# A change to a kernel

A Trainium2 kernel in Tile. Each change is traced through the code before it is run; then its result is given, and at the end why.

## The inputs

From the reference program:

~~~python
D_MODEL = 2048
BATCH = 1
SEQ = 512
DEPTH = 2
CHUNK = 64
Q_BLOCK = 128
N_A = DEPTH // 2
N_B = DEPTH - N_A
RWKV_HEAD = 64
RWKV_HEADS = D_MODEL // RWKV_HEAD
DECAY_LORA = max(32, int(round(1.8 * D_MODEL ** 0.5 / 32)) * 32)
AAA_LORA = max(32, int(round(1.8 * D_MODEL ** 0.5 / 32)) * 32)
GN_EPS = 64e-5
DIFF_HEADS = D_MODEL // 256
DIFF_HEAD_DIM = D_MODEL // DIFF_HEADS // 2
SUBLN_EPS = 1e-5
DEEPNORM_ALPHA = (2.0 * DEPTH) ** 0.25
DEEPNORM_BETA = (8.0 * DEPTH) ** -0.25
LN_EPS = 1e-5
kernel_name = "yoco_rwkv7_diffattn_deepnorm"
_drawn_inputs = setup_inputs
def setup_inputs(seed: int = 0) -> dict:
    key = jax.random.key(seed)
    ks = jax.random.split(key, 32)
    C, H, N, dh = D_MODEL, RWKV_HEADS, RWKV_HEAD, DIFF_HEAD_DIM
    f32 = jnp.float32
    nrm = lambda k, shape, s: jax.random.normal(k, shape, f32) * s
    return {
        "x": jax.random.normal(ks[0], (BATCH, SEQ, C), f32),
        "a_mu_proj": jax.random.uniform(ks[1], (N_A, 4, C), f32),
        "a_mu_lora": jax.random.uniform(ks[2], (N_A, 2, C), f32),
        "a_w_in": nrm(ks[3], (N_A, 4, C, C), C ** -0.5),
        "a_w0": jax.random.uniform(ks[4], (N_A, C), f32, -6.0, 0.0),
        "a_w1": nrm(ks[5], (N_A, C, DECAY_LORA), C ** -0.5),
        "a_w2": nrm(ks[6], (N_A, DECAY_LORA, C), 0.1 * DECAY_LORA ** -0.5),
        "a_a0": nrm(ks[7], (N_A, C), 0.5),
        "a_a1": nrm(ks[8], (N_A, C, AAA_LORA), C ** -0.5),
        "a_a2": nrm(ks[9], (N_A, AAA_LORA, C), 0.3 * AAA_LORA ** -0.5),
        "a_k_k": 0.85 + nrm(ks[10], (N_A, C), 0.05),
        "a_k_a": 1.0 + nrm(ks[11], (N_A, C), 0.05),
        "a_r_k": -0.04 + nrm(ks[12], (N_A, H, N), 0.1),
        "a_gn_g": 1.0 + nrm(ks[13], (N_A, C), 0.05),
        "a_gn_b": nrm(ks[14], (N_A, C), 0.01),
        "a_w_out": nrm(ks[15], (N_A, C, C), C ** -0.5 * DEEPNORM_BETA),
        "w_k_shared": nrm(ks[16], (C, C), C ** -0.5),
        "w_v_shared": nrm(ks[17], (C, C), C ** -0.5),
        "b_w_qg": nrm(ks[18], (N_B, C, 2 * C), C ** -0.5),
        "b_lambda": nrm(ks[19], (N_B, 4, dh), 0.1),
        "b_subln_g": 1.0 + nrm(ks[20], (N_B, 2 * dh), 0.05),
        "b_w_out": nrm(ks[21], (N_B, C, C), C ** -0.5 * DEEPNORM_BETA),
        "ln_g": 1.0 + nrm(ks[22], (DEPTH, C), 0.05),
        "ln_b": nrm(ks[23], (DEPTH, C), 0.01),
    }
def setup_inputs(seed=0):
    import zlib
    import numpy as np
    out = dict(_drawn_inputs(seed))
    spreads = {}
    factors = {'a_mu_lora': 5.817,
     'a_w1': 8.0,
     'a_w2': 8.0,
     'a_a1': 2.852,
     'a_a2': 2.835,
     'a_k_k': 7.453,
     'a_k_a': 6.206,
     'a_gn_g': 6.546,
     'a_gn_b': 25.435,
     'b_lambda': 8.0,
     'b_subln_g': 8.0,
     'ln_b': 3.693}
    for name, (base, spread) in spreads.items():
        noise = np.random.default_rng([zlib.crc32(name.encode()), seed]).standard_normal(out[name].shape)
        drawn = base * np.exp(spread * noise) if base else spread * noise
        out[name] = __import__('jax').numpy.asarray(drawn.astype(out[name].dtype))
    for name, factor in factors.items():
        out[name] = (out[name] * factor).astype(out[name].dtype)
    return out
~~~

## The kernel

This version passes the check below.

~~~python
import math
from contextlib import ExitStack
import numpy as np
import concourse.bass as bass
import concourse.tile as tile
from concourse import mybir
from concourse._compat import with_exitstack
F32 = mybir.dt.float32
F32R = mybir.dt.float32r
I32 = mybir.dt.int32
AF = mybir.ActivationFunctionType
ALU = mybir.AluOpType
AX = mybir.AxisListType
PSUM = bass.MemoryType.PSUM
DRAM = bass.MemoryType.DRAM
P = 128
C = 2048
T = 512
NT = C // P
HALF = 8
L = 64
NCH = T // L
NPAIR = NT
GRP = 4
LORA = 96
K0 = math.exp(-0.5)
ALPHA = (2.0 * 2) ** 0.25
LN_EPS = 1e-5
GN_EPS = 64e-5
SUBLN_EPS = 1e-5
NH = 8
WL = 3
DH = 128
SCALE = DH ** -0.5
LAM_INIT = 0.8 - 0.6 * math.exp(-0.3 * 1)
RSQRT_SEED = float(0x5F1FFFF9)
RS_C = -0.703952253 * 0.375
C_ID, C_ONE, C_OB, C_CEN, C_LE, C_LT, C_HS, C_SC, C_DIST = 0, 128, 256, 384, 512, 576, 640, 642, 1154
N_DIST = 128 + 256 + 384 + 512
N_CONST = C_DIST + N_DIST
VECS = ["mu0", "mu1", "mu2", "mu3", "ml0", "ml1", "w0", "a0", "kk", "ka", "rk", "gg", "gb", "lg0", "lg1", "lb0", "lb1"]
def const_table():
    t = np.zeros((P, N_CONST), np.float32)
    i = np.arange(P)
    same = (i[:, None] // L == i[None, :] // L).astype(np.float32)
    t[:, C_ID:C_ID + P] = np.eye(P)
    t[:, C_ONE:C_ONE + P] = 1.0
    t[:, C_OB:C_OB + P] = same
    t[:, C_CEN:C_CEN + P] = np.eye(P) - same / L
    j = (i % L)[:, None]
    s = np.arange(L)[None, :]
    t[:, C_LE:C_LE + L] = j <= s
    t[:, C_LT:C_LT + L] = j < s
    t[:, C_HS] = i < L
    t[:, C_HS + 1] = i >= L
    t[:, C_SC:C_SC + T] = (np.arange(T) % L != 0)[None, :]
    o = C_DIST
    for b in range(4):
        n = (b + 1) * P
        tq = b * P + i[:, None]
        tk = np.arange(n)[None, :]
        d = np.abs(tq - tk).astype(np.float32)
        d[(tk // L) > (tq // L)] = 1e30
        t[:, o:o + n] = d
        o += n
    return t
class Fill:
    def __init__(self):
        self.t, self.jobs = 0, []
    def add(self, job, delay=0):
        self.jobs.append([self.t + delay, job])
    def tick(self):
        self.t += 1
        for j in list(self.jobs):
            if j[0] <= self.t:
                try:
                    j[0] = self.t + next(j[1])
                except StopIteration:
                    self.jobs.remove(j)
    def drain(self):
        while self.jobs:
            self.tick()
@with_exitstack
def trunk(ctx, tc, xT, wts, vecs, w1, a1, wa2, lamb, subg, consts, outT):
    nc = tc.nc
    V, S, G = nc.vector, nc.scalar, nc.gpsimd
    fill = Fill()
    def mm(*args, **kw):
        tc.keep_in_program_order(nc.tensor.matmul(*args, **kw))
    def transpose(*args):
        tc.keep_in_program_order(nc.tensor.transpose(*args))
    def dma(dst, src):
        tc.keep_in_program_order(nc.sync.dma_start(dst, src))
    def dma_x(dst, src):
        tc.keep_in_program_order(G.dma_start(dst, src))
    const = ctx.enter_context(tc.tile_pool(name="const", bufs=1))
    dram = ctx.enter_context(tc.tile_pool(name="dram", bufs=1, space=DRAM))
    wp = ctx.enter_context(tc.tile_pool(name="wp", bufs=2))
    xa = ctx.enter_context(tc.tile_pool(name="xa", bufs=NT))
    ps_mm = ctx.enter_context(tc.tile_pool(name="ps_mm", bufs=2, space=PSUM))
    cst = const.tile([P, C_SC], F32, name="cst")
    ident = cst[:, C_ID:C_ID + P]
    ones = cst[:, C_ONE:C_ONE + P]
    onesb = cst[:, C_OB:C_OB + P]
    cen = cst[:, C_CEN:C_CEN + P]
    m_le = cst[:, C_LE:C_LE + L]
    m_lt = cst[:, C_LT:C_LT + L]
    hsel = cst[:, C_HS:C_HS + 2]
    vec = const.tile([P, len(VECS), NT], F32, name="vec")
    dma(vec, vecs)
    def vcol(name, m):
        k = VECS.index(name)
        return vec[:, k, m:m + 1]
    omu = const.tile([P, 6, NT], F32, name="omu")
    V.tensor_scalar(omu, vec[:, 0:6], -1.0, 1.0, ALU.mult, ALU.add)
    der = const.tile([P, 4, NT], F32, name="der")
    V.tensor_scalar_mul(der[:, 0], vec[:, VECS.index("w0")], 0.5)
    V.tensor_scalar_mul(der[:, 1], vec[:, VECS.index("a0")], 0.5)
    V.tensor_scalar_mul(der[:, 2], vec[:, VECS.index("ka")], 0.5)
    V.tensor_scalar(der[:, 3], vec[:, VECS.index("ka")], -0.5, 1.0, ALU.mult, ALU.add)
    blocks = [(wts[f"in{i}"], m) for i in range(4) for m in range(NT)] + [(wts["oa"], m) for m in range(NT)]
    order = []
    for h in range(NH):
        order += [(h, kind, e) for kind in ("kvqg" if h < NH - 2 else "kvq") for e in range(2)]
    order += [(h, "g", e) for h in (NH - 2, NH - 1) for e in range(2)]
    blocks += [(wts[kind], 2 * h + e) for h, kind, e in order]
    blocks += [(wts["ob"], m) for m in range(NT)]
    paired = [i * NT for i in range(4)] + [5 * NT]
    QT = 4
    quarters = []
    for b in range(len(blocks)):
        if b in paired:
            quarters += [(b + e, q) for q in range(4) for e in range(2)]
        elif b - 1 not in paired:
            quarters += [(b, q) for q in range(4)]
    halves = [(b, q // 2) for b, q in quarters if q % 2 == 0]
    raws, wparts, place = {}, {}, {bq: i for i, bq in enumerate(quarters)}
    loaded = [0]
    def w_load():
        if loaded[0] < len(halves):
            b, hf = halves[loaded[0]]
            loaded[0] += 1
            w, m = blocks[b]
            raws[b, hf] = wp.tile([P, HALF, P], F32, tag="wraw", name="wraw", bufs=WL)
            dma(raws[b, hf], w[m, :, hf * HALF:(hf + 1) * HALF, :])
    def w_split(i):
        if i < len(quarters):
            b, q = quarters[i]
            k = q % 2 * QT
            raw = raws[b, q // 2][:, k:k + QT]
            hi = wp.tile([P, QT, P], F32R, tag="whi", name="whi", bufs=3)
            lo = wp.tile([P, QT, P], F32R, tag="wlo", name="wlo", bufs=3)
            S.copy(hi, raw)
            V.tensor_sub(lo, raw, hi.bitcast(F32))
            wparts[b, q] = (hi, lo)
            if q % 2:
                w_load()
    at = [0]
    def step(ps, b, kt, xparts):
        k = kt % QT
        if k == 0:
            w_split(place[b, kt // QT] + 2)
        hi, lo = wparts[b, kt // QT]
        xh, xl = xparts[kt]
        mm(ps, lhsT=hi[:, k, :], rhs=xh, start=(kt == 0), stop=False)
        mm(ps, lhsT=hi[:, k, :], rhs=xl, start=False, stop=False)
        mm(ps, lhsT=lo[:, k, :], rhs=xh, start=False, stop=(kt == NT - 1))
    def product(xparts, after=None):
        ps = ps_mm.tile([P, T], F32, tag="mm", name="mm")
        for kt in range(NT):
            step(ps, at[0], kt, xparts)
            if after is not None:
                after(kt)
            fill.tick()
        at[0] += 1
        return ps
    def products(xparts, n, begin, end, make=None, after=None):
        first = 0
        if at[0] in paired:
            pss = [ps_mm.tile([P, T], F32, tag="mm", name="mm") for _ in range(2)]
            for e in range(2):
                begin(e)
            for kt in range(NT + 1):
                if make is not None:
                    make()
                if kt < NT:
                    step(pss[0], at[0], kt, xparts)
                    fill.tick()
                if kt == NT - 1:
                    end(0, pss[0])
                if kt:
                    step(pss[1], at[0] + 1, kt - 1, xparts)
                    fill.tick()
            end(1, pss[1])
            at[0] += 2
            first = 2
        for p in range(first, n):
            begin(p)
            end(p, product(xparts, after if p == n - 1 else None))
    def split(src, pool):
        hi = pool.tile([P, T], F32R, tag="xh", name="xh")
        lo = pool.tile([P, T], F32R, tag="xl", name="xl")
        S.copy(hi, src)
        V.tensor_sub(lo, src, hi.bitcast(F32))
        return hi, lo
    def rsqrt(src, pool, shape, tag, bufs=2, act=False):
        def t(n):
            return pool.tile(shape, F32, tag=tag + n, name="nr" + n, bufs=bufs)
        def square(dst, y, scale):
            if act:
                S.activation(dst, y, AF.Square, scale=scale)
            else:
                V.scalar_tensor_tensor(dst, y, scale * scale, y, ALU.mult, ALU.mult)
        y, u = t("y"), t("u")
        V.tensor_scalar(y.bitcast(I32), src.bitcast(I32), -0.5, RSQRT_SEED, ALU.mult, ALU.add)
        square(u, y, 1.0)
        V.tensor_mul(u, u, src)
        V.scalar_tensor_tensor(y, u, -2.38924456, y, ALU.add, ALU.mult)
        square(u, y, 0.703952253)
        V.tensor_mul(u, u, src)
        V.scalar_tensor_tensor(u, u, -10.0 / 3.0, u, ALU.add, ALU.mult)
        V.scalar_tensor_tensor(y, u, 5.0, y, ALU.add, ALU.mult)
        return y
    def x_tile(m, first=False):
        xt = pm.tile([P, T + 1], F32, tag="xin", name="xin", bufs=3)
        (dma if first else dma_x)(xt, xT[m])
        return xt
    def mix(xt, i, m, on_pool):
        sc, mu = omu[:, i, m:m + 1], vec[:, i, m:m + 1]
        xp = xt[:, 0:T]
        t = pm.tile([P, T], F32, tag="xm", name="xm", bufs=3)
        S.mul(t, xt[:, 1:T + 1], sc)
        if on_pool:
            G.tensor_scalar(xp, xp, mu, 0.0, ALU.mult, ALU.add)
            G.tensor_add(t, t, xp)
        else:
            V.scalar_tensor_tensor(t, xp, mu, t, ALU.mult, ALU.add)
        return t
    class Mixed:
        def __init__(self, i):
            self.i, self.parts, self.x = i, [], []
        def make(self):
            m = len(self.parts)
            while len(self.x) < min(m + 4, NT):
                self.x.append(x_tile(len(self.x), self.i == 0 and len(self.x) < 3))
            lo = xa.tile([P, T], F32R, tag="xl", name="xl")
            hi = xa.tile([P, T], F32R, tag="xh", name="xh")
            raw = mix(self.x[m], self.i, m, m % 3 == 2)
            S.copy(hi, raw)
            V.tensor_sub(lo, raw, hi.bitcast(F32))
            self.parts.append((hi, lo))
        def early(self, kt):
            if kt % 2 == 0:
                self.make()
        def late(self):
            if len(self.parts) < NT:
                self.make()
    def dtile(name, shape):
        return dram.tile(shape, F32, name=name)
    def dtiles(name, shape):
        return [dtile(f"{name}{p}", shape) for p in range(NPAIR)]
    d_r, d_y = (dtiles(n, [P, T]) for n in ("d_r", "d_y"))
    d_ar = dtiles("d_ar", [P, 2, T])
    d_be = dtiles("d_be", [P, NCH, P])
    d_kz = dtiles("d_kz", [P, 2 * T + NCH])
    d_rb = dtiles("d_rb", [P, NCH, L])
    NSYS = GRP * 2 * NCH
    H2 = L // 2
    d_at = [dtile(f"d_at{g}", [NSYS, L, L]) for g in range(NPAIR // GRP)]
    d_x = [dtile(f"d_x{g}", [NSYS, L, L]) for g in range(NPAIR // GRP)]
    d_xt = [dtile(f"d_xt{g}", [NSYS, H2, H2]) for g in range(NPAIR // GRP)]
    lo_, hi_ = slice(0, L), slice(L, P)
    HEADS = ((0, lo_), (1, hi_))
    done = set()
    def until(*keys):
        while not all(k in done for k in keys):
            yield 1
    def ch(t):
        return t.rearrange("p (c t) -> p c t", t=L)
    def over(m, shape):
        return m.rearrange("p (o t) -> p o t", o=1).broadcast_to(shape)
    ctxM = ExitStack()
    pm = ctxM.enter_context(tc.tile_pool(name="pm", bufs=1))
    ctx1 = ExitStack()
    p1 = ctx1.enter_context(tc.tile_pool(name="p1", bufs=1))
    ps_b = [ctx1.enter_context(tc.tile_pool(name="ps_k", bufs=6, space=PSUM))]
    def big():
        return ps_b[0].tile([P, T], F32, tag="big", name="big")
    h_w = p1.tile([LORA, T], F32, name="h_w")
    h_a = p1.tile([LORA, T], F32, name="h_a")
    scm = p1.tile([P, T], F32, name="scm")
    ctx0 = ExitStack()
    p0 = ctx0.enter_context(tc.tile_pool(name="p0", bufs=1, side="right"))
    w2t = {}
    def load_w2(p):
        w2s = p1.tile([LORA, 2, P], F32, tag="w2s", name="w2s", bufs=2)
        dma(w2s, wa2[:, :, p * P:(p + 1) * P])
        w2t[p] = w2s
    def low_rank():
        w1s = p0.tile([P, NT, LORA], F32, name="w1s")
        a1s = p0.tile([P, NT, LORA], F32, name="a1s")
        dma(w1s, w1)
        dma(a1s, a1)
        dma(scm, consts[:, C_SC:C_SC + T])
        yield 4
        ps_w = big()
        ps_a = big()
        for m in range(NT):
            xt = x_tile(m)
            yield 4
            tw = mix(xt, 4, m, False)
            ta = mix(xt, 5, m, True)
            yield 5
            mm(ps_w[:LORA], lhsT=w1s[:, m, :], rhs=tw, start=(m == 0), stop=(m == NT - 1))
            yield 1
            mm(ps_a[:LORA], lhsT=a1s[:, m, :], rhs=ta, start=(m == 0), stop=(m == NT - 1))
        S.activation(h_w, ps_w[:LORA], AF.Tanh)
        S.copy(h_a, ps_a[:LORA])
        done.add("lora")
    def store_r(p, rs):
        yield 3
        dma(d_r[p], rs)
        done.add(("r", p))
    for j in range(WL):
        if j == 2:
            dma(cst, consts[:, :C_SC])
        w_load()
        if j == 0:
            xr = Mixed(0)
            xr.make()
    w_split(0)
    w_split(1)
    xr.make()
    xr.make()
    xk = Mixed(1)
    fill.add(low_rank(), 34)
    def begin_r(p):
        if p == NPAIR - 2:
            load_w2(0)
    def end_r(p, ps):
        rs = p0.tile([P, T], F32, tag="rs", name="rs", bufs=2)
        S.copy(rs, ps)
        fill.add(store_r(p, rs))
    products(xr.parts, NPAIR, begin_r, end_r, xr.late, xk.early)
    while "lora" not in done or ("r", NPAIR - 1) not in done:
        fill.tick()
    ctx0.close()
    ctxI = ExitStack()
    inv = ctxI.enter_context(tc.tile_pool(name="inv", bufs=1, side="right"))
    bda = inv.tile([P, 4, P], F32, name="bda")
    bdx2 = inv.tile([P, 4, P], F32, name="bdx2")
    G.memset(bda, 0.0)
    G.memset(bdx2, 0.0)
    bd1 = [p1.tile([P, NCH, P], F32, name=f"bd1{i}") for i in range(2)]
    for t_ in bd1:
        G.memset(t_, 0.0)
    def t1(name, bufs=1):
        return p1.tile([P, T], F32, tag=name, name=name, bufs=bufs)
    pre = {}
    def decay(p):
        rt = t1("rt", 2)
        dma(rt, d_r[p])
        w2s = w2t.pop(p)
        yield 2
        if p + 1 < NPAIR:
            load_w2(p + 1)
        pw = big()
        mm(pw, lhsT=w2s[:, 0], rhs=h_w, start=True, stop=True)
        sg = t1("sg")
        S.activation(sg, pw, AF.Tanh, scale=0.5, bias=der[:, 0, p:p + 1])
        V.tensor_scalar(sg, sg, 0.5, 0.5, ALU.mult, ALU.add)
        cs = t1("cs")
        V.tensor_tensor_scan(cs, scm, sg, 0.0, ALU.mult, ALU.add)
        gx = p1.tile([P, NCH, L + 1], F32, tag="gx", name="gx", bufs=2)
        G.memset(gx[:, :, 0:1], 1.0)
        S.activation(gx[:, :, 1:L + 1], ch(cs), AF.Exp, scale=-K0)
        gi = t1("gi", 2)
        S.activation(gi, cs, AF.Exp, scale=K0)
        yield 3
        pa = big()
        mm(pa, lhsT=w2s[:, 1], rhs=h_a, start=True, stop=True)
        ta = t1("ta", 2)
        S.activation(ta, pa, AF.Tanh, scale=0.5, bias=der[:, 1, p:p + 1])
        kp = t1("kp", 2)
        S.activation(kp, ta, AF.Identity, scale=der[:, 2, p:p + 1], bias=der[:, 3, p:p + 1])
        AR = p1.tile([P, 2, T], F32, tag="AR1", name="AR1", bufs=2)
        V.tensor_mul(ch(AR[:, 1]), ch(rt), gx[:, :, 1:L + 1])
        kz = p1.tile([P, 2 * T + NCH], F32, tag="kz", name="kz", bufs=2)
        V.tensor_copy(kz[:, 2 * T:], gx[:, :, L:L + 1].rearrange("p c o -> p (c o)"))
        pre[p] = (rt, gx, gi, ta, kp, AR, kz)
    def phase1(p, ks):
        rt, gx, gi, ta, kp, AR, kz = pre.pop(p)
        sq = t1("sq")
        S.activation(sq, ks, AF.Square, scale=vcol("kk", p))
        V.tensor_mul(kp, ks, kp)
        yield 2
        pn = big()
        for b in range(4):
            mm(pn[:, 2 * b:2 * b + 2], lhsT=sq[:, b * P:(b + 1) * P], rhs=hsel, start=True, stop=True)
        nv = p1.tile([P, 8], F32, tag="nv", name="nv", bufs=2)
        V.tensor_scalar_max(nv, pn[:, 0:8], 1e-24)
        rn = rsqrt(nv, p1, [P, 8], "n8")
        rb = p1.tile([P, 8, L], F32, tag="rb", name="rb")
        S.mul(rb, rn.rearrange("p (b o) -> p b o", o=1).broadcast_to([P, 8, L]), RS_C)
        V.scalar_tensor_tensor(kz[:, T:2 * T], rt, vcol("rk", p), kp, ALU.mult, ALU.mult)
        yield 5
        bd = bd1[p % 2]
        pi = big()
        for b in range(4):
            mm(pi[:, b * P:(b + 1) * P], lhsT=rb[:, 2 * b:2 * b + 2, :].rearrange("p a b -> p (a b)"), rhs=ident,
               start=True, stop=True)
        kk = t1("kkn")
        V.scalar_tensor_tensor(kk, ks, vcol("kk", p), pi, ALU.mult, ALU.mult)
        V.tensor_mul(ch(AR[:, 0]), ch(kk), gx[:, :, 0:L])
        V.scalar_tensor_tensor(kk, ta, 1.0, kk, ALU.add, ALU.mult)
        for h, r in HEADS:
            V.scalar_tensor_tensor(bd[r, :, h * L:(h + 1) * L], ch(kk[r]), 0.5, ch(gi[r]), ALU.mult, ALU.mult)
        yield 5
        V.tensor_mul(kz[:, 0:T], kp, gi)
        dma(d_ar[p], AR)
        yield 1
        ab = p1.tile([P, 2, NCH, L], F32, tag="ab", name="ab", bufs=2)
        for q in range(2):
            cq = slice(q * 4, q * 4 + 4)
            pab = big()
            for i in range(4):
                c = q * 4 + i
                mm(pab[:, i * P:(i + 1) * P], lhsT=bd[:, c, :], rhs=AR[:, :, c * L:(c + 1) * L], start=True, stop=True)
            pv = pab.rearrange("p (c two t) -> p c two t", two=2, t=L)
            S.copy(ab[:, 0, cq], pv[:, :, 0])
            V.tensor_tensor(ab[:, 1, cq], pv[:, :, 1], over(m_le, [P, 4, L]), ALU.mult)
            yield 2
        dma(d_kz[p], kz)
        dma(d_be[p], bd)
        yield 3
        dma(d_rb[p], ab[:, 1])
        g, pl = p // GRP, p % GRP
        for h, r in HEADS:
            s0 = (pl * 2 + h) * NCH
            dma(d_at[g][s0:s0 + NCH].rearrange("c j t -> j c t"), ab[r, 0])
        done.add(("p1", p))
    NS = 4
    def solve(g):
        yield from until(("p1", g * GRP + GRP - 1))
        yield 6
        z = inv.tile([P, H2, H2], F32, tag="z", name="z")
        at_ = inv.tile([P, H2, H2], F32, tag="at", name="at")
        for b in range(2):
            q = slice(b * H2, (b + 1) * H2)
            dma(at_[b * NSYS:(b + 1) * NSYS], d_at[g][:, q, q])
        G.memset(z, 0.0)
        G.memset(z.rearrange("p i c -> p (i c)")[:, 0::H2 + 1], 1.0)
        yield 6
        E = G
        for j in range(H2 - 1):
            n = j + 1
            ni = H2 - 1 - j
            tm = inv.tile([P, 256], F32, tag="tm", name="tm")
            tv = tm[:, 0:ni * n].rearrange("p (i c) -> p i c", c=n)
            E.tensor_tensor(tv, z[:, j:j + 1, 0:n].broadcast_to([P, ni, n]),
                            at_[:, j, j + 1:H2].rearrange("p (i o) -> p i o", o=1).broadcast_to([P, ni, n]), ALU.mult)
            E.tensor_tensor(z[:, j + 1:H2, 0:n], z[:, j + 1:H2, 0:n], tv, ALU.subtract)
            yield 2
        zt = inv.tile([P, H2, H2], F32, tag="at", name="zt")
        V.tensor_copy(zt[NSYS:P], z[NSYS:P].rearrange("p i c -> p c i"))
        yield 8
        for b in range(2):
            q = slice(b * H2, (b + 1) * H2)
            dma(d_x[g][:, q, q], z[b * NSYS:(b + 1) * NSYS])
        dma(d_xt[g], zt[NSYS:P])
        done.add(("inv", g))
    def join(g):
        yield from until(("inv", g))
        yield 6
        def sets(ap):
            return ap.rearrange("(e s) j t -> s j e t", s=4)
        for pl in range(GRP):
            sy = slice(pl * 16, pl * 16 + 16)
            x1r = inv.tile([P, NS, H2], F32, tag="x1r", name="x1r")
            for s4 in range(4):
                r = slice(s4 * H2, (s4 + 1) * H2)
                dma(bda[r, :, r], sets(d_at[g][sy, 0:H2, H2:L])[s4])
                dma(bdx2[r, :, r], sets(d_xt[g][sy])[s4])
                dma(x1r[r], sets(d_x[g][sy, 0:H2, 0:H2])[s4])
            yield 10
            pw = big()
            for e in range(NS):
                mm(pw[:, e * H2:(e + 1) * H2], lhsT=bda[:, e, :], rhs=x1r[:, e, :], start=True, stop=True)
            wv = inv.tile([P, NS, H2], F32, tag="wv", name="wv")
            S.copy(wv, pw[:, 0:NS * H2].rearrange("p (e c) -> p e c", c=H2))
            yield 2
            px = big()
            for e in range(NS):
                mm(px[:, e * H2:(e + 1) * H2], lhsT=bdx2[:, e, :], rhs=wv[:, e, :], start=True, stop=True)
            xv = inv.tile([P, NS, H2], F32, tag="xv", name="xv")
            S.mul(xv, px[:, 0:NS * H2].rearrange("p (e c) -> p e c", c=H2), -1.0)
            yield 3
            for s4 in range(4):
                dma(sets(d_x[g][sy, H2:L, 0:H2])[s4], xv[s4 * H2:(s4 + 1) * H2])
            done.add(("x", g * GRP + pl))
        done.add(("solve", g))
    def each_group(f):
        for g in range(NPAIR // GRP):
            yield from f(g)
    fill.add(each_group(solve))
    fill.add(each_group(join))
    xv_ = Mixed(2)
    def begin_k(p):
        fill.add(decay(p), (8, 16, 9)[p] if p < 3 else 0)
    def end_k(p, ps):
        ks = t1("ks", 2)
        S.copy(ks, ps)
        fill.add(phase1(p, ks))
    products(xk.parts, NPAIR, begin_k, end_k, xk.late, xv_.early)
    ctx2 = ExitStack()
    p2 = None
    fixed, vts, lds, sts = {}, {}, {}, {}
    def open_p2():
        nonlocal p2, ps_u, ps_y
        ctx1.close()
        p2 = ctx2.enter_context(tc.tile_pool(name="p2", bufs=2, reuse_waits="tile"))
        ps_b[0] = ctx2.enter_context(tc.tile_pool(name="ps_b", bufs=3, space=PSUM))
        ps_u = ctx2.enter_context(tc.tile_pool(name="ps_u", bufs=2, space=PSUM))
        ps_y = ctx2.enter_context(tc.tile_pool(name="ps_y", bufs=1, space=PSUM))
        for nm in ("K", "X"):
            fixed[nm] = p2.tile([P, NCH, P], F32, name=f"bd{nm}", bufs=1)
            G.memset(fixed[nm], 0.0)
        for i in range(2):
            fixed[i] = p2.tile([P, 2, NCH, P], F32, name=f"qs{i}", bufs=1)
            G.memset(fixed[i], 0.0)
    ps_u = ps_y = None
    def load_b(p):
        yield from until(("p1", p))
        B = p2.tile([P, NCH, P], F32, tag="B", name="B", bufs=1)
        dma(B, d_be[p])
        lds[p] = [B]
    def load_k(p):
        for h, r in HEADS:
            dma(fixed["K"][r, :, (1 - h) * L:(2 - h) * L], ch(d_kz[p][r, 0:T]))
        yield 0
    def load_ar(p):
        AR = p2.tile([P, 2, T], F32, tag="AR", name="AR", bufs=1)
        dma(AR, d_ar[p])
        lds[p].append(AR)
        done.add(("ar", p))
        yield 0
    def load_x(p):
        yield from until(("x", p))
        X = fixed["X"]
        g, pl = p // GRP, p % GRP
        R = p2.tile([P, NCH, 2, L], F32, tag="R", name="R", bufs=1)
        bz = p2.tile([P, T], F32, tag="bz", name="bz", bufs=1)
        gls = p2.tile([P, NCH], F32, tag="gls", name="gls", bufs=3)
        dma(R[:, :, 1, :], d_rb[p])
        dma(bz, d_kz[p][:, T:2 * T])
        dma(gls, d_kz[p][:, 2 * T:])
        for h, r in HEADS:
            s0 = (pl * 2 + h) * NCH
            m_ = h * L + H2
            dma(X[h * L:m_, :, h * L:m_], d_x[g][s0:s0 + NCH, 0:H2, 0:H2].rearrange("c i e -> i c e"))
            dma(X[m_:(h + 1) * L, :, h * L:(h + 1) * L], d_x[g][s0:s0 + NCH, H2:L].rearrange("c i e -> i c e"))
        sts[p] = dict(R=R, bz=bz, gls=gls)
        done.add(("ldx", p))
    def start_loads(p, delay=0):
        for f in (load_b, load_ar, load_x, load_k):
            fill.add(f(p), delay)
    def phase2(p):
        yield from until(("v", p), ("ar", p), ("ldx", p))
        if p >= 2:
            yield from until(("chain", p - 2))
        (B, AR), vt, st = lds.pop(p), vts.pop(p), sts[p]
        R = st["R"]
        K, X, Q = fixed["K"], fixed["X"], fixed[p % 2]
        LAR = p2.tile([P, 2, 2, NCH, L], F32, tag="LAR", name="LAR")
        W = p2.tile([P, 2, NCH, 2, L], F32, tag="W", name="W")
        for h, r in HEADS:
            dma(LAR[r, h], d_ar[p][r].rearrange("p w (c t) -> p w c t", t=L))
        G.memset(W[lo_, 0, 0, 0], 0.0)
        G.memset(W[hi_, 1, 0, 0], 0.0)
        more = p + 1 < NPAIR
        for q in range(2):
            cq = slice(q * 4, q * 4 + 4)
            pt = big()
            for i in range(4):
                transpose(pt[:, i * P:(i + 1) * P], B[:, q * 4 + i, :], ident)
            ptv = pt.rearrange("p (c t) -> p c t", t=P)
            S.copy(R[lo_, cq, 0], ptv[lo_, :, 0:L])
            S.copy(R[hi_, cq, 0], ptv[hi_, :, L:P])
            yield 1
        if more:
            fill.add(load_b(p + 1), 3)
        for q in range(2):
            cq = slice(q * 4, q * 4 + 4)
            pk = big()
            for i in range(4):
                c = q * 4 + i
                mm(pk[:, i * P:(i + 1) * P], lhsT=K[:, c, :], rhs=AR[:, :, c * L:(c + 1) * L], start=True, stop=True)
            pkv = pk.rearrange("p (c two t) -> p c two t", two=2, t=L)
            for h, r in ((0, hi_), (1, lo_)):
                for w, msk in ((0, m_lt), (1, m_le)):
                    V.tensor_tensor(LAR[r, h, w, cq], pkv[r, :, w], over(msk[r], [L, 4, L]), ALU.mult)
            yield 2
        if more:
            fill.add(load_ar(p + 1), 3)
        pt = big()
        for c in range(NCH):
            cs = slice(c * L, (c + 1) * L)
            for h, r in ((0, hi_), (1, lo_)):
                mm(pt[r, cs], lhsT=vt[:, cs], rhs=cen[:, h * L:(h + 1) * L], start=True, stop=True)
            if c % 4 == 3:
                cq = slice(c - 3, c + 1)
                ptv = pt.rearrange("p (c o t) -> p c o t", t=L, o=1)[:, cq]
                S.copy(W[hi_, 0, cq], ptv[hi_].broadcast_to([L, 4, 2, L]))
                S.copy(W[lo_, 1, cq], ptv[lo_].broadcast_to([L, 4, 2, L]))
                yield 1
        for q in range(2):
            cq = slice(q * 4, q * 4 + 4)
            pt = big()
            for i in range(4):
                transpose(pt[:, i * P:(i + 1) * P], K[:, q * 4 + i, :], ident)
            ptv = pt.rearrange("p (c t) -> p c t", t=P)
            S.copy(Q[hi_, 0, cq, 0:L], ptv[hi_, :, 0:L])
            S.copy(Q[lo_, 1, cq, 0:L], ptv[lo_, :, L:P])
            yield 1
        if more:
            fill.add(load_k(p + 1), 3)
        for q in range(2):
            cq = slice(q * 4, q * 4 + 4)
            px = big()
            for i in range(4):
                c = q * 4 + i
                mm(px[:, i * P:(i + 1) * P], lhsT=X[:, c, :], rhs=R[:, c].rearrange("p a t -> p (a t)"), start=True, stop=True)
            pxv = px.rearrange("p (c t) -> p c t", t=P)
            S.mul(Q[lo_, 0, cq], pxv[lo_], -1.0)
            S.mul(Q[hi_, 1, cq], pxv[hi_], -1.0)
            yield 1 + (q == 0)
        pb_ = big()
        mm(pb_, lhsT=onesb, rhs=st["bz"], start=True, stop=True)
        bv = p2.tile([P, T], F32, tag="bv", name="bv")
        V.tensor_mul(bv, vt, pb_)
        if more:
            fill.add(load_x(p + 1), 3)
        st.update(W=W, Q=Q, bv=bv, LAR=LAR)
        yield 1
        done.add(("p2", p))
    def phases2():
        yield 8
        for p in range(NPAIR):
            yield from phase2(p)
    def chains():
        for p in range(NPAIR):
            yield from until(("p2", p))
            yield from chain(p)
            fill.add(post(p), 1)
    def chain(p):
        st = sts[p]
        W, LAR, Q, gls = st["W"], st["LAR"], st["Q"], st["gls"]
        py = ps_y.tile([P, T], F32, tag="y", name="y")
        for c in range(NCH):
            pu = ps_u.tile([P, T], F32, tag="u", name="u")
            for h, r in HEADS:
                mm(pu[r, 0:L], lhsT=LAR[:, h, 0, c], rhs=W[:, h, c, 0], start=True, stop=True)
            with tc.high_priority():
                S.copy(W[lo_, 0, c, 1], pu[lo_, 0:L])
                V.tensor_copy(W[hi_, 1, c, 1], pu[hi_, 0:L])
            cs = slice(c * L, (c + 1) * L)
            gl = gls[:, c:c + 1]
            if c + 1 < NCH:
                nl = p2.tile([P, L], F32, tag="nl", name="nl")
                for h, r in HEADS:
                    G.tensor_scalar(nl[r], W[r, h, c, 0], gl[r], 0.0, ALU.mult, ALU.add)
            yield 1
            if c + 1 < NCH:
                pm_ = ps_u.tile([P, T], F32, tag="u", name="u")
                for h, r in HEADS:
                    mm(pm_[r, 0:L], lhsT=Q[:, h, c, 0:L], rhs=W[:, h, c, 1], start=True, stop=True)
                with tc.high_priority():
                    for h, r in HEADS:
                        V.scalar_tensor_tensor(W[r, h, c + 1, 0], pm_[r, 0:L], gl[r], nl[r], ALU.mult, ALU.add)
            for h, r in HEADS:
                mm(py[r, cs], lhsT=W[:, h, c, 0], rhs=LAR[:, h, 1, c], start=True, stop=False)
                mm(py[r, cs], lhsT=W[:, h, c, 1], rhs=Q[:, h, c, L:P], start=False, stop=True)
            yield 1
        ys = p2.tile([P, T], F32, tag="ys", name="ys", bufs=1)
        S.copy(ys, py)
        st["ys"] = ys
        y2 = p2.tile([P, T], F32, tag="y2", name="y2", bufs=1)
        S.activation(y2, py, AF.Square)
        st["y2"] = y2
        done.add(("chain", p))
    def post(p):
        st = sts.pop(p)
        ys, y2, bv = st["ys"], st["y2"], st["bv"]
        yield 1
        pv = big()
        mm(pv, lhsT=onesb, rhs=y2, start=True, stop=True)
        V.tensor_scalar(y2, pv, 1.0 / L, GN_EPS, ALU.mult, ALU.add)
        rs = rsqrt(y2, p2, [P, T], "ng", 1, True)
        V.scalar_tensor_tensor(ys, ys, RS_C, rs, ALU.mult, ALU.mult)
        V.scalar_tensor_tensor(bv, ys, vcol("gg", p), bv, ALU.mult, ALU.add)
        yield 10
        dma(d_y[p], bv)
        done.add(("y", p))
    xg = Mixed(3)
    def begin_v(p):
        if p == 2:
            while ("p1", NPAIR - 1) not in done:
                fill.tick()
            open_p2()
            start_loads(0)
            fill.add(phases2())
            fill.add(chains())
    def end_v(p, ps):
        vts[p] = pm.tile([P, T], F32, tag="vt", name="vt", bufs=3)
        S.copy(vts[p], ps)
        done.add(("v", p))
    products(xv_.parts, NPAIR, begin_v, end_v, xv_.late, xg.early)
    while ("solve", NPAIR // GRP - 1) not in done:
        fill.tick()
    ctxI.close()
    ctxG = ExitStack()
    pg = ctxG.enter_context(tc.tile_pool(name="pg", bufs=2, side="right", reuse_waits="tile"))
    xb = None
    ths, oparts = {}, []
    def gates():
        for p in range(NPAIR):
            yield from until("xb", ("th", p))
            th = ths.pop(p)
            y = pg.tile([P, T], F32, tag="yl", name="yl")
            dma(y, d_y[p])
            yield 3
            V.scalar_tensor_tensor(y, y, vcol("gb", p), th, ALU.add, ALU.mult)
            hi = xb.tile([P, T], F32R, tag="xh", name="xh")
            lo = xb.tile([P, T], F32R, tag="xl", name="xl")
            S.mul(hi, y, 0.5)
            V.scalar_tensor_tensor(lo, y, 0.5, hi.bitcast(F32), ALU.mult, ALU.subtract)
            oparts.append((hi, lo))
            yield 1
    fill.add(gates())
    GL = 4
    def begin_g(p):
        nonlocal xb
        if p == GL:
            while ("y", NPAIR - 1) not in done:
                fill.tick()
            ctx2.close()
            ctxM.close()
            xb = ctx.enter_context(tc.tile_pool(name="xb", bufs=NT, reuse_waits="tile"))
            done.add("xb")
    def end_g(p, ps):
        th = pg.tile([P, T], F32, tag="th", name="th", bufs=GL + 1)
        S.activation(th, ps, AF.Tanh, scale=0.5)
        V.scalar_tensor_tensor(th, th, 1.0, ps, ALU.add, ALU.mult)
        ths[p] = th
        done.add(("th", p))
    products(xg.parts, NPAIR, begin_g, end_g, xg.late)
    fill.drain()
    ctxG.close()
    class Norm:
        def __init__(self, pool, psum):
            self.pool, self.psum, self.z, self.d_sb = pool, psum, [], None
        def t(self, tag, bufs=1):
            return self.pool.tile([P, T], F32, tag=tag, name=tag, bufs=bufs)
        def add(self, zt, m):
            if m == 0:
                pss = self.psum.tile([P, T], F32, tag="st", name="st")
                mm(pss, lhsT=ones, rhs=zt, start=True, stop=True)
                self.s = self.t("lns")
                S.mul(self.s, pss, 1.0 / P)
                V.tensor_sub(zt, zt, self.s)
                self.a1, self.a2 = zt, self.t("lna2")
                S.activation(self.a2, zt, AF.Square)
            elif m < NT - 1:
                q = self.t("lnq", 2)
                S.activation(q, zt, AF.Square)
                if m == 1:
                    a1 = self.t("lna1")
                    G.tensor_add(a1, self.a1, zt)
                    self.a1 = a1
                else:
                    G.tensor_add(self.a1, self.a1, zt)
                V.tensor_add(self.a2, self.a2, q)
            self.z.append(zt)
        def finish(self):
            last = self.z[-1]
            sq = self.t("lnq", 2)
            S.activation(sq, last, AF.Square)
            pt = self.psum.tile([P, T], F32, tag="st", name="st")
            for i, src in enumerate((self.a1, self.a2, last, sq)):
                for b in range(4):
                    mm(pt[:, i * 4 + b:i * 4 + b + 1], lhsT=src[:, b * P:(b + 1) * P], rhs=ones[:, 0:1],
                       start=True, stop=True)
            def c(n):
                return self.pool.tile([P, 4], F32, tag="lc" + n, name="lc" + n, bufs=1)
            mean, var, sq4 = c("m"), c("v"), c("s")
            V.tensor_scalar_mul(mean, pt[:, 0:4], 1.0 / C)
            V.tensor_scalar(var, pt[:, 4:8], 1.0 / C, LN_EPS, ALU.mult, ALU.add)
            V.scalar_tensor_tensor(mean, pt[:, 8:12], 1.0 / C, mean, ALU.mult, ALU.add)
            V.scalar_tensor_tensor(var, pt[:, 12:16], 1.0 / C, var, ALU.mult, ALU.add)
            V.tensor_mul(sq4, mean, mean)
            V.tensor_sub(var, var, sq4)
            q = rsqrt(var, self.pool, [P, 4], "nl", 1)
            V.scalar_tensor_tensor(mean, mean, RS_C, q, ALU.mult, ALU.mult)
            out = []
            for i, src in enumerate((q, mean)):
                wide = self.t(f"lw{i}")
                v3 = wide.rearrange("p (b t) -> p b t", t=P)
                b3 = src.rearrange("p (b o) -> p b o", o=1).broadcast_to([P, 4, P])
                if i == 0:
                    V.tensor_scalar_mul(v3, b3, RS_C)
                else:
                    S.copy(v3, b3)
                po = self.psum.tile([P, T], F32, tag=f"so{i}", name="so", bufs=1)
                for b in range(4):
                    mm(po[:, b * P:(b + 1) * P], lhsT=wide[:, b * P:(b + 1) * P], rhs=ident, start=True, stop=True)
                out.append(po)
            self.q, self.d = out
        def apply(self, out, z, bias, gain, ngain, on_pool):
            if on_pool:
                if self.d_sb is None:
                    self.d_sb = self.t("lnd")
                    S.copy(self.d_sb, self.d)
                V.tensor_mul(out, z, self.q)
                G.tensor_sub(out, out, self.d_sb)
                S.activation(out, out, AF.Identity, scale=gain, bias=bias)
            else:
                e = self.t("lne", 4)
                S.activation(e, self.d, AF.Identity, scale=ngain, bias=bias)
                V.tensor_mul(out, z, self.q)
                V.scalar_tensor_tensor(out, out, gain, e, ALU.mult, ALU.add)
    ctxL = ExitStack()
    pl_ = ctxL.enter_context(tc.tile_pool(name="pl", bufs=2, reuse_waits="tile"))
    ps_l = ctxL.enter_context(tc.tile_pool(name="ps_l", bufs=2, space=PSUM))
    ln = Norm(pl_, ps_l)
    lt = const.tile([P, 4], F32, name="lt")
    dma(lt, lamb)
    sgt = const.tile([P, 2], F32, name="sgt")
    dma(sgt, subg)
    nlam = const.tile([P, 1], F32, name="nlam")
    def lam():
        V.tensor_scalar_mul(sgt, sgt, 0.5 * (1.0 - LAM_INIT) * RS_C)
        lp = const.tile([P, 2], F32, name="lp")
        V.tensor_mul(lp[:, 0:1], lt[:, 0:1], lt[:, 1:2])
        V.tensor_mul(lp[:, 1:2], lt[:, 2:3], lt[:, 3:4])
        yield 8
        plm = ps_l.tile([P, T], F32, tag="st", name="st")
        mm(plm[:, 0:2], lhsT=ones, rhs=lp, start=True, stop=True)
        S.activation(lp, plm[:, 0:2], AF.Exp)
        V.tensor_sub(nlam, lp[:, 1:2], lp[:, 0:1])
        V.tensor_scalar_add(nlam, nlam, -LAM_INIT)
    fill.add(lam(), 32)
    ngain = const.tile([P, 2, NT], F32, name="ngain")
    k = VECS.index("lg0")
    V.tensor_scalar_mul(ngain, vec[:, k:k + 2], -1.0)
    def resid1(m):
        xt = pl_.tile([P, T], F32, tag="xin", name="xin", bufs=3)
        dma_x(xt, xT[m][:, 1:T + 1])
        yield 6
        if m:
            S.mul(xt, xt, ALPHA)
            G.tensor_sub(xt, xt, ln.s)
        res[m] = xt
    res = {}
    def end_oa(m, ps):
        zf = xa.tile([P, T], F32, tag="xl", name="zt")
        if m == 0:
            V.scalar_tensor_tensor(zf, res[m], ALPHA, ps, ALU.mult, ALU.add)
        else:
            V.tensor_add(zf, res[m], ps)
        ln.add(zf, m)
    products(oparts, NT, lambda m: fill.add(resid1(m), 2), end_oa)
    ln.finish()
    x1 = []
    for m in range(NT):
        t = pl_.tile([P, T], F32, tag="x1t", name="x1t", bufs=6)
        ln.apply(t, ln.z[m], vcol("lb0", m), vcol("lg0", m), ngain[:, 0, m:m + 1], m > 0)
        x1.append(split(t, xa))
    ctxL.close()
    ctxB = ExitStack()
    pb = ctxB.enter_context(tc.tile_pool(name="pb", bufs=2, reuse_waits="tile"))
    ps_s = ctxB.enter_context(tc.tile_pool(name="ps_s", bufs=2, space=PSUM))
    ps_t = ctxB.enter_context(tc.tile_pool(name="ps_t", bufs=2, space=PSUM))
    ps_o = ctxB.enter_context(tc.tile_pool(name="ps_o", bufs=2, space=PSUM))
    dist = pb.tile([P, N_DIST], F32, name="dist", bufs=1)
    dma(dist, consts[:, C_DIST:C_DIST + N_DIST])
    heads = {}
    oparts2 = []
    def attention(h):
        hd = heads[h]
        bias = dist
        ratio = 2.0 ** (-8.0 / NH)
        G.tensor_scalar_mul(bias, dist, -ratio if h == 0 else ratio)
        osb = pb.tile([P, 4, 2 * DH], F32, tag="osb", name="osb", bufs=2)
        ssq = pb.tile([P, 4], F32, tag="ssq", name="ssq")
        vtm = pb.tile([P, 4, 2, P], F32, tag="vtm", name="vtm", bufs=1)
        yield 2
        for e in range(2):
            pt = ps_t.tile([P, T], F32, tag="t", name="t")
            for b in range(4):
                transpose(pt[:, b * P:(b + 1) * P], hd["v"][e][:, b * P:(b + 1) * P], ident)
            S.copy(vtm[:, :, e, :], pt.rearrange("p (b t) -> p b t", t=P))
            yield 1
        done.add(("vtm", h))
        def block(b, off):
            n = (b + 1) * P
            pj, zj = [], []
            for j in range(2):
                pss = ps_s.tile([P, T], F32, tag="s", name="s")
                mm(pss[:, :n], lhsT=hd["q"][j][:, b * P:(b + 1) * P], rhs=hd["k"][j][:, :n], start=True, stop=True)
                sc = pb.tile([P, T], F32, tag=f"sc{j}", name="sc")
                V.scalar_tensor_tensor(sc[:, :n], pss[:, :n], SCALE, bias[:, off:off + n], ALU.mult, ALU.add)
                mx = pb.tile([P, 1], F32, tag="mx", name="mx")
                V.tensor_reduce(mx, sc[:, :n], axis=AX.X, op=ALU.max, negate=True)
                zz = pb.tile([P, 1], F32, tag=f"zz{j}", name="zz")
                S.activation(sc[:, :n], sc[:, :n], AF.Exp, bias=mx, accum_out=zz)
                V.reciprocal(zz, zz)
                pj.append(sc)
                zj.append(zz)
                yield 2
            V.tensor_mul(zj[1], zj[1], nlam)
            V.tensor_scalar_mul(pj[1][:, :n], pj[1][:, :n], zj[1])
            V.scalar_tensor_tensor(pj[0][:, :n], pj[0][:, :n], zj[0], pj[1][:, :n], ALU.mult, ALU.add)
            yield 8
            pt = ps_t.tile([P, T], F32, tag="t", name="t")
            for e in range(b + 1):
                transpose(pt[:, e * P:(e + 1) * P], pj[0][:, e * P:(e + 1) * P], ident)
            at_ = pb.tile([P, T], F32, tag="at", name="at", bufs=1)
            S.copy(at_[:, :n], pt[:, :n])
            yield 3
            po = ps_o.tile([P, T], F32, tag="o", name="o")
            for e in range(b + 1):
                mm(po[:, 0:2 * DH], lhsT=at_[:, e * P:(e + 1) * P], rhs=vtm[:, e].rearrange("p a d -> p (a d)"),
                   start=(e == 0), stop=(e == b))
            S.copy(osb[:, b, :], po[:, 0:2 * DH])
            S.activation(pj[1][:, 0:2 * DH], po[:, 0:2 * DH], AF.Square, accum_out=ssq[:, b:b + 1])
            done.add(("blk", h, b))
        off = 0
        for b in range(4):
            fill.add(block(b, off))
            off += (b + 1) * P
            yield 8
        yield from until(*[("blk", h, b) for b in range(4)])
        V.tensor_scalar(ssq, ssq, 1.0 / (2 * DH), SUBLN_EPS, ALU.mult, ALU.add)
        rr = rsqrt(ssq, pb, [P, 4], "n4")
        for b in range(4):
            S.mul(osb[:, b, :], osb[:, b, :], rr[:, b:b + 1])
        yield 8
        yield from until(("g", h))
        for e in range(2):
            pt = ps_o.tile([P, T], F32, tag="o", name="o")
            for b in range(4):
                transpose(pt[:, b * P:(b + 1) * P], osb[:, b, e * DH:(e + 1) * DH], ident)
            gt = hd["gt"][e]
            V.scalar_tensor_tensor(gt, pt, sgt[:, e:e + 1], gt, ALU.mult, ALU.mult)
            oparts2.append(split(gt, xb))
            yield 1
        done.add(("att", h))
    def end_b(i, ps):
        h, kind, e = order[i]
        hd = heads.setdefault(h, {"k": [], "v": [], "q": [], "gt": []})
        if kind == "g":
            th = pb.tile([P, T], F32, tag=f"gt{e}", name="gt", bufs=1)
            S.activation(th, ps, AF.Tanh, scale=0.5)
            V.scalar_tensor_tensor(th, th, 1.0, ps, ALU.add, ALU.mult)
            hd["gt"].append(th)
            if e == 1:
                done.add(("g", h))
        else:
            t = pb.tile([P, T], F32, tag=f"{kind}{e}", name=f"t{kind}", bufs=2 if kind != "v" else 1)
            S.copy(t, ps)
            hd[kind].append(t)
            if kind == "q" and e == 1:
                fill.add(attention(h))
    products(x1, len(order), lambda i: None, end_b)
    fill.drain()
    ctxB.close()
    pl_ = ctx.enter_context(tc.tile_pool(name="pl2", bufs=2, reuse_waits="tile"))
    ps_l = ctx.enter_context(tc.tile_pool(name="ps_l2", bufs=2, space=PSUM))
    ln = Norm(pl_, ps_l)
    res = {}
    def resid2(m):
        xh, xl = x1[m]
        r = pl_.tile([P, T], F32, tag="rs", name="rs", bufs=3)
        yield 6
        if m:
            V.scalar_tensor_tensor(r, xl.bitcast(F32), ALPHA, ln.s, ALU.mult, ALU.subtract)
        else:
            V.tensor_scalar_mul(r, xl.bitcast(F32), ALPHA)
        V.scalar_tensor_tensor(r, xh.bitcast(F32), ALPHA, r, ALU.mult, ALU.add)
        res[m] = r
    def end_ob(m, ps):
        zt = xa.tile([P, T], F32, tag="xl", name="zt")
        V.tensor_add(zt, res[m], ps)
        ln.add(zt, m)
    products(oparts2, NT, lambda m: fill.add(resid2(m), 2), end_ob)
    ln.finish()
    for m in range(NT):
        zt = ln.z[m]
        ln.apply(zt, zt, vcol("lb1", m), vcol("lg1", m), ngain[:, 1, m:m + 1], m % 3 != 0)
        dma(outT[m], zt)
def _layout(inp):
    a = {k: np.asarray(v) for k, v in inp.items()}
    def wt(w):
        return np.ascontiguousarray(w.reshape(NT, P, NT, P).transpose(2, 1, 0, 3))
    def cols(v):
        return v.reshape(NT, P).T
    d = {}
    xT = a["x"][0].T
    d["xT"] = np.ascontiguousarray(np.concatenate([np.zeros((C, 1), xT.dtype), xT], 1).reshape(NT, P, T + 1))
    for i in range(4):
        d[f"w_in{i}"] = wt(a["a_w_in"][0, i])
    d["w_oa"] = wt(a["a_w_out"][0])
    d["w_k"] = wt(a["w_k_shared"])
    d["w_v"] = wt(a["w_v_shared"])
    d["w_q"] = wt(a["b_w_qg"][0][:, :C])
    d["w_g"] = wt(a["b_w_qg"][0][:, C:])
    d["w_ob"] = wt(a["b_w_out"][0])
    vv = [a["a_mu_proj"][0, i] for i in range(4)] + [a["a_mu_lora"][0, i] for i in range(2)]
    vv += [a["a_w0"][0], a["a_a0"][0], a["a_k_k"][0], a["a_k_a"][0], a["a_r_k"][0].reshape(-1), a["a_gn_g"][0],
           a["a_gn_b"][0], a["ln_g"][0], a["ln_g"][1], a["ln_b"][0], a["ln_b"][1]]
    d["vecs"] = np.ascontiguousarray(np.stack([cols(v) for v in vv], 1))
    for n in ("w1", "a1"):
        d[n] = np.ascontiguousarray(a["a_" + n][0].reshape(NT, P, LORA).transpose(1, 0, 2))
    d["wa2"] = np.ascontiguousarray(np.stack([a["a_w2"][0], a["a_a2"][0]], 1))
    d["lamb"] = np.ascontiguousarray(a["b_lambda"][0].T)
    d["subg"] = np.ascontiguousarray(a["b_subln_g"][0].reshape(2, P).T)
    d["consts"] = const_table()
    return d
def _build(tc, ap, outT):
    wts = {k[2:]: v for k, v in ap.items() if k.startswith("w_")}
    trunk(tc, ap["xT"], wts, ap["vecs"], ap["w1"], ap["a1"], ap["wa2"], ap["lamb"], ap["subg"], ap["consts"], outT)
def kernel(**inputs):
    import concourse.bacc as bacc
    from concourse.bass_utils import run_bass_kernel_spmd
    arrs = _layout(inputs)
    nc = bacc.Bacc("TRN2", target_bir_lowering=False, num_devices=1)
    ap = {k: nc.dram_tensor(f"in_{k}", v.shape, mybir.dt.from_np(v.dtype), kind="ExternalInput").ap()
          for k, v in arrs.items()}
    outT = nc.dram_tensor("outT", (NT, P, T), F32, kind="ExternalOutput").ap()
    with tile.TileContext(nc, schedule_with_timeline_sim=True) as tc:
        _build(tc, ap, outT)
    r = run_bass_kernel_spmd(nc, [{f"in_{k}": v for k, v in arrs.items()}], core_ids=[0])
    o = r.results[0]["outT"]
    return np.ascontiguousarray(o.reshape(C, T).T).reshape(1, T, C)
~~~

## The check

Each version is built for the chip and then run in the instruction-level simulator with its race detector on. The run must end, and the outputs must be finite and agree with the reference within bounds. A version can fail by a data race, a semaphore race, a deadlock, NaN or inf, wrong values, a read of memory that it has not written, or a refusal by the build. The simulator fills memory that was never written with NaN and refuses most reads of bytes that still belong to an earlier tile. Tile gives a tile its slot at its first write; tiles of one tag take their slots in the order in which the code first writes them, while other ready work may be reordered; a deadlock over slots is found when the kernel is built.

## Change 1, to the kernel above

~~~diff
--- before.py
+++ after.py
@@ -142,7 +142,7 @@
             loaded[0] += 1
             w, m = blocks[b]
             raws[b, hf] = wp.tile([P, HALF, P], F32, tag="wraw", name="wraw", bufs=WL)
-            dma(raws[b, hf], w[m, :, hf * HALF:(hf + 1) * HALF, :])
+            S.dma_start(raws[b, hf], w[m, :, hf * HALF:(hf + 1) * HALF, :])
     def w_split(i):
         if i < len(quarters):
             b, q = quarters[i]
@@ -595,11 +595,13 @@
             for i in range(4):
                 c = q * 4 + i
                 mm(pk[:, i * P:(i + 1) * P], lhsT=K[:, c, :], rhs=AR[:, :, c * L:(c + 1) * L], start=True, stop=True)
+                if i == 1:
+                    yield 1
             pkv = pk.rearrange("p (c two t) -> p c two t", two=2, t=L)
             for h, r in ((0, hi_), (1, lo_)):
                 for w, msk in ((0, m_lt), (1, m_le)):
                     V.tensor_tensor(LAR[r, h, w, cq], pkv[r, :, w], over(msk[r], [L, 4, L]), ALU.mult)
-            yield 2
+            yield 1
         if more:
             fill.add(load_ar(p + 1), 3)
         pt = big()
@@ -630,10 +632,12 @@
             for i in range(4):
                 c = q * 4 + i
                 mm(px[:, i * P:(i + 1) * P], lhsT=X[:, c, :], rhs=R[:, c].rearrange("p a t -> p (a t)"), start=True, stop=True)
+                if i == 1:
+                    yield 1
             pxv = px.rearrange("p (c t) -> p c t", t=P)
             S.mul(Q[lo_, 0, cq], pxv[lo_], -1.0)
             S.mul(Q[hi_, 1, cq], pxv[hi_], -1.0)
-            yield 1 + (q == 0)
+            yield 1
         pb_ = big()
         mm(pb_, lhsT=onesb, rhs=st["bz"], start=True, stop=True)
         bv = p2.tile([P, T], F32, tag="bv", name="bv")
~~~

### Trace

1. The hunks, in order.
 - `w_load`: the weight load into `raws[b, hf]` (tag `wraw`, `bufs=WL`=3, [128, 8, 128] F32) moves from `dma` (SP queue, kept in program order) to `S.dma_start` (ACT queue, no `keep_in_program_order`).
 - `phase2`, K loop: a `yield 1` after the matmul i=1 into `pk` (tag `big`, pool `ps_b`, 3 banks); the trailing `yield 2` becomes `yield 1`.
 - `phase2`, X loop: a `yield 1` after i=1 into `px` (tag `big`); the trailing `yield 1 + (q == 0)` becomes `yield 1`.

2. Weight load, legality. `S` is `nc.scalar`. The Trainium skill's DMA page says a plain copy may be issued from ACT as HWDGE. Source `w[m, :, hf*8:(hf+1)*8, :]` and destination are both F32, so there is no cast; partition is dim 0 with 128 rows. Descriptors: 128 rows of 4 KiB, far below 65,535 per engine. Legal.

3. Weight load, data order. Does losing `keep_in_program_order` lose a dependency? The readers are `S.copy(hi, raw)` and `V.tensor_sub(lo, raw, hi.bitcast(F32))` through tracked tiles; Tile draws RAW from the DMA to both readers and a release from both readers to the next owner of the slot. These do not come from the ordering call. The source is an external input nobody writes. No race.

4. Weight load, slots. Three slots; start: `w_load()` for j=0,1,2 fills halves 0,1,2. `w_split(0)` reads half 0 of block 0. In a paired block quarters run (0,0),(1,0),(0,1),(1,1), and halves are (0,0),(1,0),(0,1),(1,1). `w_split(2)` is (0,1), q odd, so `w_load` requests half 3 after both reads of (0,0) are traced; its slot is that of half 0. `w_split(3)` frees half 1 for half 4. Each request follows the last readers of the slot it takes. For unpaired blocks, the load also follows q=1 or q=3, the half's last quarter. The order holds throughout, including the last half, where `loaded[0] < len(halves)` stops it.

5. Can the ACT queue deadlock? The load of half n+3 waits on `V.tensor_sub` of half n, which waits on `S.copy(hi, raw)`, earlier on ACT. That copy waits on a `whi` slot, freed by matmuls of the quarter three back. A stalled load would hold up later ACT work such as `S.copy(ks, ps)`. Would the subtraction need later ACT work? It needs `hi` from the prior copy and a `wlo` slot, freed by matmuls of an earlier quarter. Those PE matmuls could wait on a `mm` bank whose evacuation is ACT work from an earlier `end`, already before the load in code. If the scheduler moves the load, it does so only when ready by slot allocation; the load is requested in the same code position, so its own dependencies, on the readers of the half it replaces, point backward. Formerly SP DMAs were ordered; loosening that removes edges. Closed: no cycle.

6. First-write order within `wraw`: each tile has one writer, the DMA, and the tag is served in code order. Without the keep call, could half 4 take a slot before half 3? Tiles of one tag are first written in code order, so no.

7. K loop with the new yield. At q=0: `pk = big()`, matmuls i=0,1, yield, then i=2,3. During the yield other fill jobs run, such as `chain(p-1)`. Three `big` banks are present. Jobs that call `big()`: phase2 (one generator), `post` (one `pv`, written and evacuated without a yield inside), `low_rank`, `decay` and late `phase1` (finished before `open_p2`), and `join`, whose `pw` and `px` are evacuated before each yield. So at most `pk` plus successive tiles is live. A `join` running three or more allocations in the gap?

8. Per tick each job advances once, so between the halves of `pk` there is one tick: at most one `big` from `join` and one from `post`, perhaps two posts. Were three taken, the third would have to take a slot that one of the first two frees, since the release of `pk`'s slot needs matmuls 2,3 that PE program order places later. `post` for p is added after `chain(p)`, which lasts 16 ticks, while post allocates only once; two in one gap cannot occur. Allocations in the gap: at most 2, leaving pk plus two = three banks. Each of those is evacuated on its own. Closed.

9. Operands across the K gap. AR and K are read after the yield: `load_k(p+1)` and `load_ar(p+1)` are added only after this loop, so neither buffer is rewritten. The X gap likewise: `load_x(p + 1)` is added later, and Q is guarded by `("chain", p - 2)`.

10. Tick pace. K is still 2 ticks per q; X at q=1 is now 2 where it was 1. So phase2 lengthens by one tick. With T0 the tick of `begin_v(2)`: `yield 8` starts phase2(0) at tick 9. Ticks: B 9, 10; K 11–14; v 15, 16; K transposes 17, 18; X 19–22; `bv` at 23. `load_x(p + 1), 3` runs at 26, after phases2 polled in that tick, so phase2(1) starts at 27. Period 18, `bv` of p at 23+18p (formerly 22+17p). `chain` takes 16 ticks and does not limit.

11. Does `vt` (bufs=3) tolerate this? `S.copy(vts[15], ps)` needs a slot held by vt12, 13 or 14; vt12 is freed first, by `V.tensor_mul(bv, vt, pb_)`, at 23+216=239. Product 15 ends at tick 224. The solve wait adds none: solves (82 ticks each from k tick 85) end near 413, the last join near 479, against T0+224=512. The g products start paired: `pss[1]` is first written after tick 226 and takes v15's `mm` bank. Formerly `bv` of 12 fell in tick 226, just ahead; now 13 ticks behind.

12. The cycle: `pss[1]` matmul waits for `S.copy(vts[15], ps)`, which waits for vt12's release, which waits for phase2(12)'s `pb_` matmul, placed later on PE by `keep_in_program_order`. For `pss[0]`, vt11 is freed at 221, before 225, so it holds.

13. Forecast: the moved load and split loops are sound in data, but the extra tick closes a slot cycle over `vt`, `mm` and PE order on every schedule; the build should report a deadlock.

Verdict before the run: it deadlocks (chance of passing: 7 in 100).

### Result

The version deadlocked.

~~~text
DeadlockException: Deadlock detected!
Tile W_9996 (needed by I-9999, InstMemset from kernel.py::578) is waiting for a slot of tag 'W' (without tag= or offset=, a tile's tag is its name) of pool 'p2' (bufs=2); all of that tag's slots are held by W_9166, W_9601.
Tile vt_9573 (needed by I-9574, InstTensorCopy from kernel.py::719) is waiting for a slot of tag 'vt' (without tag= or offset=, a tile's tag is its name) of pool 'pm' (bufs=3); all of that tag's slots are held by vt_8570, vt_8904, vt_9205.
Tile whi_9649 (needed by I-9651, InstTensorCopy from kernel.py::153) is waiting for a slot of tag 'whi' (without tag= or offset=, a tile's tag is its name) of pool 'wp' (bufs=3); all of that tag's slots are held by whi_9411, whi_9484, whi_9591.
Tile wraw_9653 (needed by I-9654, InstDMACopy from kernel.py::145) is waiting for a slot of tag 'wraw' (without tag= or offset=, a tile's tag is its name) of pool 'wp' (bufs=3); all of that tag's slots are held by wraw_9127, wraw_9306, wraw_9595.
Tile mm_9580 (needed by I-9655, InstMatmult from kernel.py::89) is waiting for a slot of tag 'mm' (without tag= or offset=, a tile's tag is its name) of pool 'ps_mm' (bufs=2); all of that tag's slots are held by mm_9207, mm_9579.
Tile AR_9842 (needed by I-9843, InstDMACopy from kernel.py::93) is waiting for a slot of tag 'AR' (without tag= or offset=, a tile's tag is its name) of pool 'p2' (bufs=1); all of that tag's slots are held by AR_9409.
If the tiles on a line above must be live at the same time, raise bufs= for their tag or give some of them another tag.
  line 1044, in kernel: with tile.TileContext(nc, schedule_with_timeline_sim=True) as tc:
~~~

## Trying a fix

Steps 10 to 12 found it: vt_9573 is v15, vt_8570 is v12, mm_9207 awaits the line 719 copy, and mm_9580 is `pss[1]`, first written by I-9655. The X loop's trailing `yield 1` at q=1 must go, restoring the 17-tick period without more `vt` space.

~~~diff
--- before.py
+++ after.py
@@ -638,5 +638,6 @@
             S.mul(Q[lo_, 0, cq], pxv[lo_], -1.0)
             S.mul(Q[hi_, 1, cq], pxv[hi_], -1.0)
-            yield 1
+            if q == 0:
+                yield 1
         pb_ = big()
         mm(pb_, lhsT=onesb, rhs=st["bz"], start=True, stop=True)
~~~

The X loop still splits both q, but `pb_` again falls at tick 22+17p: for p=12 that is 226, before the first write of `pss[1]`. The margin is as thin as in the passing kernel. `pb_` now follows the second half of `px` in one tick, with `px` evacuated first, so three `big` banks suffice. The unordered ACT loads could still hide a second fault, but the loads' own dependencies point backward. Chance of passing: 88 in 100.

The patched version passed the check.

The patched version passed, which fits the count for `pb_`; it was not run on a chip. It cures the fault and keeps both added yields and the ACT load, giving up the tick between `px` and `pb_` at q=1. "must go" is too strong: cutting another tick of `phase2` ahead of `pb_` would restore 17 too, and a fourth `vt` slot is another place, its space untested; neither was run. The margin stays thin.

## Why change 1 failed

The rule is that neither a slot's last release nor an instruction that the release needs may stand, in an engine's kept order, behind an instruction that waits for that slot, directly or through other slots. Here it comes from `bufs=3` on `vt`, `bufs=2` on `ps_mm` and `tc.keep_in_program_order` in `mm`. Before the change nothing but the tick count protected these lines: `pb_` of p was issued at 22+17p, so p=12 fell in tick 226, just ahead of the first `pss[1]` matmul.

On a chip. The build stops while the instructions are being ordered, so no program exists and nothing reaches a chip.

The trace in hindsight. The forecast was right, by the right cause. Steps 10 to 12 decided it, and the recount gives the same numbers, including 221 for vt11. The result bears out step 11 in that the solve wait added too few ticks to bring `bv` of 12 ahead of `pss[1]`. The patched version keeps the ACT load and the split loops, which supports steps 3 to 9. The stalled `wraw`, `whi`, `AR` and `W` tiles are most likely downstream.

To carry over. When a yield is added to a cooperative job that frees slots of another loop's tag, count, for every trip, the ticks to the in-order instruction that the release needs, and compare that with the first instruction in the same order that depends on the slot, directly or through other slots.
